# A change to a kernel

A Trainium2 kernel in raw Bass. Each change is traced through the code before it is run; then its result is given, and at the end why.

## The inputs

From the reference program:

~~~python
D_MODEL = 1024
BATCH = 1
SEQ = 256
DEPTH = 2
HEAD_DIM = 64
N_HEADS = D_MODEL // HEAD_DIM
H_DSA = N_HEADS // 2
H_FOX = N_HEADS - H_DSA
D_LATENT = D_MODEL // 8
H_IDX = 8
D_IDX = 64
TOPK_MAX = 256
Q_BLOCK = 128
D_FF = ((8 * D_MODEL // 3 + 127) // 128) * 128
N_BUCKETS = 32
MAX_DISTANCE = 128
EPS = 1e-6
NEG = -1e30
kernel_name = 'hybrid_dsa_fox_macaron'
_drawn_inputs = setup_inputs
def setup_inputs(seed: int = 0) -> dict:
    key = jax.random.key(seed)
    ks = jax.random.split(key, 20)
    in_width = H_DSA * HEAD_DIM + D_LATENT + H_IDX * D_IDX + D_IDX + H_IDX + 3 * H_FOX * HEAD_DIM + H_FOX
    f32 = jnp.float32
    def nrm(k, shape, fan_in):
        return jax.random.normal(k, shape, f32) * (fan_in ** -0.5)
    def gain(k, shape):
        return 1.0 + 0.05 * jax.random.normal(k, shape, f32)
    return {
        'x': jax.random.normal(ks[0], (BATCH, SEQ, D_MODEL), f32),
        'ffn1_norm': gain(ks[1], (DEPTH, D_MODEL)),
        'ffn1_gate': nrm(ks[2], (DEPTH, D_MODEL, D_FF), D_MODEL),
        'ffn1_up': nrm(ks[3], (DEPTH, D_MODEL, D_FF), D_MODEL),
        'ffn1_down': nrm(ks[4], (DEPTH, D_FF, D_MODEL), D_FF),
        'mix_norm': gain(ks[5], (DEPTH, D_MODEL)),
        'w_in': nrm(ks[6], (DEPTH, D_MODEL, in_width), D_MODEL),
        'b_forget': 2.0 + 3.0 * jax.random.uniform(ks[7], (DEPTH, H_FOX), f32),
        'ckv_norm': gain(ks[8], (DEPTH, D_LATENT)),
        'w_uk': nrm(ks[9], (DEPTH, D_LATENT, H_DSA, HEAD_DIM), D_LATENT),
        'w_uv': nrm(ks[10], (DEPTH, D_LATENT, H_DSA, HEAD_DIM), D_LATENT),
        'w_out': nrm(ks[11], (DEPTH, D_MODEL, D_MODEL), D_MODEL),
        'ffn2_norm': gain(ks[12], (DEPTH, D_MODEL)),
        'ffn2_gate': nrm(ks[13], (DEPTH, D_MODEL, D_FF), D_MODEL),
        'ffn2_up': nrm(ks[14], (DEPTH, D_MODEL, D_FF), D_MODEL),
        'ffn2_down': nrm(ks[15], (DEPTH, D_FF, D_MODEL), D_FF),
        'rel_bias': 0.5 * jax.random.normal(ks[16], (N_BUCKETS, H_DSA), f32),
        'final_norm': gain(ks[17], (D_MODEL,)),
    }
def setup_inputs(seed=0):
    import zlib
    import numpy as np
    out = dict(_drawn_inputs(seed))
    spreads = {}
    factors = {}
    for name, (base, spread) in spreads.items():
        noise = np.random.default_rng([zlib.crc32(name.encode()), seed]).standard_normal(out[name].shape)
        drawn = base * np.exp(spread * noise) if base else spread * noise
        out[name] = __import__('jax').numpy.asarray(drawn.astype(out[name].dtype))
    for name, factor in factors.items():
        out[name] = (out[name] * factor).astype(out[name].dtype)
    return out
~~~

## The kernel

This version passes the check below. Parts that the changes do not touch are left out, as marked.

~~~python
from contextlib import ExitStack
import numpy as np
import concourse.bass as bass
from concourse import mybir
F32 = mybir.dt.float32
F32R = mybir.dt.float32r
BF16 = mybir.dt.bfloat16
ALU = mybir.AluOpType
ACT = mybir.ActivationFunctionType
P = 128
D = 1024
S = 256
S3 = 3 * P
DEPTH = 2
NB = S // P
KT = D // P
HD = 64
NH = 8
TOPK = S // 4
DFF = ((8 * D // 3 + P - 1) // P) * P
NF = DFF // P
NBUCKET = 32
MAXDIST = 128
EPS = 1e-6
NEG = -1e30
TAKEN = -3e38
LOWEST = -3.4e38
SCALE = HD ** -0.5
W_SCALE = NH ** -0.5
UNIT = 1024
FRONT = 2 * UNIT
CHUNK = 3 * UNIT
MIXC = 12
LC = 2 * NF + MIXC
NCHUNK = DEPTH * LC
TAB = 384
TINY = 8
KW = HD + 2 * NH
MIX_USED = [(KT * (P + KW), TINY), (FRONT, UNIT), (FRONT, UNIT), (FRONT, UNIT), (FRONT, UNIT), (FRONT, UNIT),
            (FRONT, TINY), (FRONT, UNIT), (UNIT, TINY), (FRONT, UNIT), (FRONT, UNIT), (UNIT, UNIT)]
NEXT = [(MIX_USED[0], MIX_USED[1][0]), ((FRONT, UNIT), FRONT)] * (DEPTH - 1) + [(MIX_USED[0], MIX_USED[1][0]), ((0, 0), 0)]
KI, QI, KA, QA, FX = 0, 1, 5, 9, 13
NFEAT = 21
NQI = KA - QI
NWIDE = 8
NTILE = 1 + NFEAT - QA - NWIDE
G_FFN1, G_MIX, G_FFN2, G_CKV, G_BF = 0, KT, 2 * KT, 3 * KT, 3 * KT + 1
NG = G_BF + NH
C_ID = 0
C_GN = C_ID + P
C_CM = C_GN + DEPTH * NG
C_NC = C_CM + S
C_U = C_NC + S3
NC = C_U + NB * S
C_OH = NC
def trunk(nc, x, stream, final_gain, consts, rel_bias, out, table):
    with ExitStack() as ctx:
        def sb(name, shape, dt=F32):
            return ctx.enter_context(nc.sbuf_tensor(name, shape, dt))
        def sems(names):
            return [ctx.enter_context(nc.semaphore(n)) for n in names.split()]
# ... lines 62 to 64 left out
        X = sb("X", [P, NB, D])
# ... lines 66 to 78 left out
        sig = sb("sig", [P, 2, S])
        hg = sb("hg", [P, 2, S])
# ... lines 81 to 88 left out
        val = sb("val", [P, NB, D])
# ... lines 90 to 115 left out
        prT = sb("prT", [P, 2, S3])
# ... lines 117 to 119 left out
        ohi = sb("ohi", [P, KT, S], F32R)
        olo = sb("olo", [P, KT, S], F32R)
        warm = sb("warm", [P, NB])
        spare = sb("spare", [P, 2 * NB])
        ident = cst[:, C_ID:C_ID + P]
        gains_all = cst[:, C_GN:C_CM].rearrange("p (l g) -> p l g", l=DEPTH)
        cmask = cst[:, C_CM:C_CM + S]
        noncausal = cst[:, C_NC:C_NC + S3]
        tri = cst[:, C_U:C_U + NB * S].rearrange("p (b t) -> p b t", b=NB)
        onehot = decay[0:NBUCKET, 0, :]
        rb = decay[0:NBUCKET, 1, 0:NH]
        onehot_r = ohi[0:NBUCKET, 0:2, :].rearrange("p a t -> p (a t)")[:, 0:TAB]
        rbhi, rblo = (olo[0:NBUCKET, 0, i * NH:(i + 1) * NH] for i in range(2))
        tab = prT[0:NH, 0, :]
        ps = ctx.enter_context(nc.psum_tensor("ps", [P, 8, 512], F32))
        GU = 4
        ROWS_FFN, ROWS_MIX = 2, 7
        CB = 2
        KIB = 0
        TABB = 3
        WARMB = 3
        WFB = 3
        SUM = 1
        LOGB, TURNB, PVB, FILLB, VALB = 6, 5, 4, 2, 0
        NPAIR = NH
        TILEB = 5, 4, 3, 2
        tlo = [t[:, i, :] for t in (ur, ht) for i in range(2)]
        tsum = [val[:, i // 2, D // 2 + i % 2 * S:D // 2 + (i % 2 + 1) * S] for i in range(4)]
        front_in, back_in = sems("front_in0 front_in1"), sems("back_in0 back_in1")
        lead_in, x_in = sems("lead_in0 lead_in1 lead_in2"), sems("x_in0 x_in1")
# ... lines 150 to 175 left out
        tr_mm, prT_out, pv_mm = sems("tr_mm prT_out pv_mm")
        rinv_out, prn_out, othi_out, otlo_out = sems("rinv_out prn_out othi_out otlo_out")
        (fin_out,) = sems("fin_out")
        def chunk(l, k, i=0):
            return l * LC + i * 2 + k
        def arrivals(l, k, i=0):
            return (l * (LC // 2) + i + (k // 2 + 1)) * 16
        def front_arrivals(l, k, i=0):
            return arrivals(l, k, i) if k % 2 else (l * (LC // 2) + i + k // 2) * 16
# ... lines 185 to 191 left out
            def load_front(s, i):
                sp.dma_start(raw[:, s, 0:FRONT], stream[bass.ds(i * 2 + s, 1), :, 0:FRONT].rearrange(
                    "a p n -> (a p) n")).then_inc(front_in[s], 16)
            def load_back(s, i):
                sp.dma_start(raw[:, s, FRONT:CHUNK], stream[bass.ds(i * 2 + s, 1), :, FRONT:CHUNK].rearrange(
                    "a p n -> (a p) n")).then_inc(back_in[s], 16)
            def reload(i):
                for s in range(2):
                    sp.wait_ge(w_front, (i * 2 + s - 1) * 2)
                    load_front(s, i)
                    sp.wait_ge(w_back, i * 2 + s - 1)
                    load_back(s, i)
# ... lines 204 to 217 left out
        def _(pool):
# ... lines 219 to 221 left out
            def power(n):
                for b in range(NB):
                    pool.wait_ge(ms_out, n * NB + b + 1)
                    nc.gpsimd.tensor_tensor(rstd[:, b:b + 1], ms[:, b:b + 1], mhalf[:, b:b + 1],
                                            ALU.pow).then_inc(rstd_out, 1)
            def split_front(l, m, half):
                k = NF + m
                s, at = k % 2, slice(half * UNIT, (half + 1) * UNIT)
                pool.wait_ge(w_front, chunk(l, k) * 2 + half)
                pool.wait_ge(hi_front, chunk(l, k) * 2 + (half + 1))
                nc.gpsimd.tensor_tensor(wlo[:, s, at], raw[:, s, at], whi[:, s, at].bitcast(F32),
                                        ALU.subtract).then_inc(w_front, 1)
            def split_back(l, m):
                k = NF + m
                s, at = k % 2, slice(FRONT, CHUNK)
                pool.wait_ge(w_back, chunk(l, k))
                pool.wait_ge(hi_back, chunk(l, k) + 1)
                nc.gpsimd.tensor_tensor(wlo[:, s, at], raw[:, s, at], whi[:, s, at].bitcast(F32),
                                        ALU.subtract).then_inc(w_back, 1)
            def scale(l, t0, t1):
                for t in range(t0, t1):
                    pool.wait_ge(tsum_out, l * NWIDE + (t + 1))
                    nc.gpsimd.tensor_tensor(feat[:, QA + t, :], tsum[t % 4], rows[:, :], ALU.mult).then_inc(scaled_out, 1)
            def share(l, hh):
                n, s = l * 2 * NH + hh + 1, hh % 4
                pool.wait_ge(pr_out, n)
                nc.gpsimd.tensor_tensor(rinv[:, :, hh], rsum[:, :, hh], mone[:, :], ALU.pow).then_inc(rinv_out, 1)
                pool.wait_ge(rinv_out, n)
                for b, at, m in ((0, slice(0, P), P), (1, slice(P, S3), S)):
                    t = nc.gpsimd.tensor_tensor(pr[:, s, at], pr[:, s, at], rinv[:, b, hh:hh + 1].to_broadcast([P, m]),
                                                ALU.mult)
                t.then_inc(prn_out, 1)
# ... lines 254 to 257 left out
            pool.wait_ge(rb_set, 2)
            nc.gpsimd.tensor_tensor(rblo, rb, rbhi.bitcast(F32), ALU.subtract).then_inc(rb_set, 1)
            up = slice(UNIT, FRONT)
            pool.wait_ge(lead_in[2], 16)
# ... lines 262 to 266 left out
            LAST = DEPTH * 3
# ... lines 268 to 297 left out
        def _(act):
            def split_front(l, k, i=0, used=FRONT):
                act.wait_ge(front_in[k % 2], front_arrivals(l, k, i))
                for at in (slice(0, used // 2), slice(used // 2, used)):
                    nc.scalar.copy(whi[:, k % 2, at], raw[:, k % 2, at]).then_inc(hi_front, 1)
            def split_back(l, k, i=0, used=UNIT):
                act.wait_ge(back_in[k % 2], arrivals(l, k, i))
                nc.scalar.copy(whi[:, k % 2, FRONT:FRONT + used],
                               raw[:, k % 2, FRONT:FRONT + used]).then_inc(hi_back, 1)
            def squares(n, b):
                act.wait_ge(x_ready, n * (2 * NB) + (2 * b + 2))
                nc.scalar.activation(xn[:, b, :], X[:, b, :], ACT.Square,
                                     accum_out=ss[:, b:b + 1]).then_inc(ss_out, 1)
            def norm(n, g, l, first=False):
                squares(n, 0)
                if first:
# ... lines 314 to 323 left out
            def ffn(l, phase):
                k0 = phase * (NF + MIXC)
                def step(f, i=0, back=UNIT, front=FRONT):
                    s, n = f % 2, l * (2 * NF) + i * 2 + (phase * NF + f)
                    bank = GU + 2 * s
                    if f > 0:
                        act.wait_ge(gate_mm, n + 1)
                        nc.scalar.copy(glo[:, s, :], ps[:, bank, S:2 * S]).then_inc(glo_out, 1)
                    act.wait_ge(hg_out, n + 1)
                    nc.scalar.activation(sig[:, s, :], hg[:, s, :], ACT.Sigmoid).then_inc(sig_out, 1)
                    if 0 < f < NF - 1:
                        act.wait_ge(front_done, n + 1)
                        nc.scalar.copy(ulo[:, s, :], ps[:, bank + 1, S:2 * S]).then_inc(ulo_out, 1)
                    act.wait_ge(h_out, n + 1)
                    nc.scalar.copy(hhi[:, s, :], hf[:, s, :]).then_inc(hhi_out, 1)
                    if back:
                        if f > 0:
# ... lines 341 to 362 left out
            def mix(l):
                def front(m):
                    split_front(l, NF + m, used=MIX_USED[m][0] if m < MIXC else FRONT)
                def back(m):
                    split_back(l, NF + m, used=MIX_USED[m][1] if m < MIXC else UNIT)
                def probs(hh):
                    act.wait_ge(lg_out, l * 2 * NH + hh + 1)
                    t = hh % 4
                    if hh >= 4:
                        act.wait_ge(tr_mm, l * 2 * NH + hh - 3)
                    nc.scalar.activation(pr[:, t, 0:P], lg[:, t, 0:P], ACT.Exp, bias=nm[:, t, 0:1],
                                         scale=-1.0, accum_out=rsum[:, 0, hh:hh + 1])
                    nc.scalar.activation(pr[:, t, P:S3], lg[:, t, P:S3], ACT.Exp, bias=nm[:, t, 1:2],
                                         scale=-1.0, accum_out=rsum[:, 1, hh:hh + 1]).then_inc(pr_out, 1)
                def out_high(p):
                    act.wait_ge(pv_mm, l * NPAIR + p + 1)
                    nc.scalar.copy(ohi[:, p, :], ps[:, PVB, 0:S]).then_inc(othi_out, 1)
                def query_out(j):
                    act.wait_ge(feat_mm, l * NFEAT + j + 1)
                    nc.scalar.copy(feat[:, j, :], ps[:, GU + j % 2, 0:S]).then_inc(qi_out, 1)
                if l == 0:
                    act.wait_ge(table_out, 32)
                    skew = table[:, P - 1:P - 1 + P * (TAB - 1)].rearrange("h (p y) -> p h y", y=TAB - 1)
                    act.dma_start(bias[:, :, :], skew[:, :, 0:S]).then_inc(bias_in, 16)
                    act.dma_start(fgain[:, :], final_gain).then_inc(fgain_in, 16)
                back(1)
                act.wait_ge(ct_out, l + 1)
                nc.scalar.activation(csq, ct, ACT.Square).then_inc(csq_out, 1)
                query_out(QI)
# ... lines 392 to 410 left out
                def relu_head(h):
                    act.wait_ge(idx_mm, l * NH + h + 1)
                    if h >= 4:
                        act.wait_ge(score_out, l * NH + h - 3)
                    nc.scalar.activation(relu[:, h % 4, :], ps[:, (6, 2)[h // 2 % 2] + h % 2, 0:S3], ACT.Relu,
                                         scale=SCALE * W_SCALE).then_inc(relu_out, 1)
                def key_out(j):
                    act.wait_ge(feat_mm, l * NFEAT + j + 1)
                    nc.scalar.copy(feat[:, j, :], ps[:, GU + j % 2, 0:S]).then_inc(ka_out, 1)
                def tile_low(t):
                    act.wait_ge(feat_mm, l * NFEAT + (QA + t + 1))
                    nc.scalar.copy(tlo[t % 4], ps[:, TILEB[t % 4], S:2 * S]).then_inc(tlo_out, 1)
                relu_head(0)
                relu_head(1)
# ... lines 425 to 436 left out
                for b in range(NB):
                    nc.scalar.copy(val[:, b, 0:D // 2], ps[:, b, :]).then_inc(va_out, 1)
                back(3)
                front(4)
                tile_low(0)
                back(4)
                tile_low(1)
                tile_low(2)
                front(5)
                tile_low(3)
                back(5)
                tile_low(4)
                tile_low(5)
                front(6)
                tile_low(6)
                back(6)
                tile_low(7)
                for p in range(NPAIR + 2):
                    if p >= 2:
                        out_high(p - 2)
                    if p < NPAIR:
                        probs(2 * p)
                        probs(2 * p + 1)
                    if p == 0:
                        act.wait_ge(feat_mm, l * NFEAT + (FX + 5))
                        front(7)
                        act.wait_ge(feat_mm, l * NFEAT + (FX + 6))
                        back(7)
                    if p == 1:
                        act.wait_ge(feat_mm, l * NFEAT + NFEAT)
                        front(8)
                        back(8)
                    if p == 3:
                        act.wait_ge(vf_mm, l * 2 * 4 + 2 * 2)
                        front(9)
                    if p == 4:
                        act.wait_ge(vf_mm, l * 2 * 4 + 2 * 4)
                        for b in range(NB):
                            nc.scalar.mul(val[:, b, D // 2:D], ps[:, VALB + b, :], rstd[:, b:b + 1]).then_inc(vf_out, 1)
                        back(9)
                    if p == 5:
# ... lines 478 to 519 left out
        def _(pe):
            def three(out_, a, b, start, stop):
                nc.tensor.matmul(out_, a[0], b[0], start=start, stop=False)
                nc.tensor.matmul(out_, a[0], b[1], start=False, stop=False)
                return nc.tensor.matmul(out_, a[1], b[0], start=False, stop=stop)
            def wide(bank, a, k):
                nc.tensor.matmul(ps[:, bank, :], a[0], xboth[:, k, :], start=k == 0, stop=False)
                return nc.tensor.matmul(ps[:, bank, 0:S], a[1], xhi[:, k, :], start=False, stop=k == KT - 1)
            def first(pairs, n):
                for k in range(KT):
                    pe.wait_ge(xhi_out, n + k + 1)
                    for out_, a in pairs:
                        nc.tensor.matmul(out_, a(k)[0], xhi[:, k, :], start=k == 0, stop=False)
                        nc.tensor.matmul(out_, a(k)[1], xhi[:, k, :], start=False, stop=False)
                for k in range(KT):
                    pe.wait_ge(xlo_out, n + k + 1)
                    last = [nc.tensor.matmul(out_, a(k)[0], xlo[:, k, :], start=False, stop=k == KT - 1)
                            for out_, a in pairs]
                return last
            def idle(n):
                for _ in range(n):
                    nc.tensor.matmul(ps[:, WARMB, 0:S], chi[:, 0:P], chi[:, :], start=True, stop=True)
            def lead(n):
                def lead_w(part, g, k):
                    return part[:, 0, g * UNIT + k * P:g * UNIT + (k + 1) * P]
                def gate_low(k):
                    nc.tensor.matmul(ps[:, 0, 0:S], lead_w(wlo, 0, k), xhi[:, k, :], start=False, stop=False)
# ... lines 547 to 571 left out
            def relative_bias():
                pe.wait_ge(rb_set, 3)
                nc.tensor.matmul(ps[0:NH, TABB, 0:TAB], rbhi, onehot_r, start=True, stop=False)
                nc.tensor.matmul(ps[0:NH, TABB, 0:TAB], rblo, onehot_r, start=False, stop=True).then_inc(tab_mm, 1)
            def w(s, at, n):
                return whi[:, s, at:at + n], wlo[:, s, at:at + n]
            def xt(k, b=None):
                at = slice(0, S) if b is None else slice(b * P, (b + 1) * P)
                return xhi[:, k, at], xlo[:, k, at]
            def front_here(l, k, i=0, half=1):
                pe.wait_ge(w_front, chunk(l, k, i) * 2 + (half + 1))
            def back_here(l, k, i=0):
                pe.wait_ge(w_back, chunk(l, k, i) + 1)
            def norm(n):
                for b in range(NB):
                    for k in range(KT):
                        if k % 4 == 0:
                            pe.wait_ge(x_ready, n * (2 * NB) + (2 * b + k // 4 + 1))
                        t = nc.tensor.transpose(ps[:, 4 + k // 2, S * (k % 2) + b * P:S * (k % 2) + (b + 1) * P],
                                                X[:, b, k * P:(k + 1) * P], ident)
                        if b == NB - 1 and k % 2 == 1:
                            t.then_inc(xt_mm, 1)
                    if n == 0:
                        idle((8, 2)[b])
            def spread(bank):
                for b in range(NB):
                    t = nc.tensor.matmul(ps[:, bank, b * P:(b + 1) * P], ones[:, :], diag[:, b, :], start=True, stop=True)
                return t
            def spread_rows(n, bank):
                pe.wait_ge(diag_out, n + 1)
                spread(bank).then_inc(rows_mm, 1)
# ... lines 603 to 634 left out
                def down(f, i=0):
                    s, n = f % 2, l * (2 * NF) + i * 2 + (phase * NF + f)
                    back_here(l, k0 + f, i)
                    pe.wait_ge(hlo_out, n + 1)
                    for b in range(NB):
                        h = (hhi[:, s, b * P:(b + 1) * P], hlo[:, s, b * P:(b + 1) * P])
                        for j in range(2):
                            t = three(ps[:, 2 * b + j, :], h, w(s, FRONT + j * 512, 512), f == 0, f == NF - 1)
                            if f == NF - 1 and (b, j) != (1, 1):
                                t.then_inc(acc_mm, 1)
                    t.then_inc(back_done, 1)
# ... lines 646 to 660 left out
            def mix(l):
                def front(m, half=1):
                    front_here(l, NF + m, 0, half)
                    return m % 2
                def back(m):
                    back_here(l, NF + m)
                    return m % 2
                def tile(j, s, at, midway=None, bank=GU):
                    if QI + 2 <= j < QA:
                        pe.wait_ge(qi_out, l * NQI + (j - 2))
                    elif j >= QA + NWIDE + 2:
                        pe.wait_ge(feat_out, l * NTILE + (j - QA - NWIDE))
                    elif j >= QA + NWIDE:
                        pe.wait_ge(tsum_out, l * NWIDE + (j - QA - 1))
                    for k in range(KT):
                        if midway and k == KT // 2:
                            midway()
                        t = three(ps[:, bank + j % 2, 0:S], w(s, at + k * P, P), xt(k), k == 0, k == KT - 1)
                    t.then_inc(feat_mm, 1)
                def wide_tile(t, s, at):
                    if t < 2:
                        pe.wait_ge(ka_out, l * (QA - KA) + (t + 3))
                    elif t < 4:
                        pe.wait_ge(relu_out, l * NH + NH)
                    else:
                        pe.wait_ge(tsum_out, l * NWIDE + (t - 3))
                    for k in range(KT):
                        u = wide(TILEB[t % 4], w(s, at + k * P, P), k)
                    u.then_inc(feat_mm, 1)
                def value(u, b, s, at):
                    for kk in range(2):
                        t = three(ps[:, VALB + b, :], xt(2 * u + kk, b), w(s, at + kk * 512, 512),
                                  2 * u + kk == 0, 2 * u + kk == KT - 1)
                    t.then_inc(vf_mm, 1)
                def project(k, b, s, at):
                    a = ohi[:, k, b * P:(b + 1) * P], olo[:, k, b * P:(b + 1) * P]
                    for j in range(2):
                        t = three(ps[:, 2 * b + j, :], a, w(s, at + j * 512, 512), k == 0, k == KT - 1)
                        if k == KT - 1 and j == 0:
                            t.then_inc(acc_mm, 1)
                    t.then_inc(wo_mm, 1)
                def logits(p):
                    g, h2 = divmod(p, NH // 2)
                    q, key = (QA + h2, KA + h2) if g == 0 else (FX + 2 * h2, FX + 2 * h2 + 1)
                    if p:
                        pe.wait_ge(lg_out, l * 2 * NH + 2 * p)
                    if g and h2 < 2:
                        pe.wait_ge(scaled_out, l * NWIDE + (6 + 2 * h2))
                    elif g:
                        pe.wait_ge(feat_out, l * NTILE + (2 * h2 - 1))
                    for i in range(2):
                        if g == 0:
                            nc.tensor.matmul(ps[:, LOGB + i, 0:S3], nident[:], drop[:], start=True, stop=True)
                    for i in range(2):
                        rows = slice(HD * i, HD * i + HD)
                        nc.tensor.matmul(ps[:, LOGB + i, 0:P], feat[rows, q, 0:P], feat[rows, key, 0:P],
                                         start=g == 1, stop=True, skip_group_check=True)
                    for i in range(2):
                        rows = slice(HD * i, HD * i + HD)
                        nc.tensor.matmul(ps[:, LOGB + i, P:S3], feat[rows, q, P:S], feat[rows, key, :],
                                         start=g == 1, stop=True, skip_group_check=True).then_inc(qk_mm, 1)
                def turn(hh):
                    pe.wait_ge(prn_out, l * 2 * NH + (hh + 1))
                    if hh:
                        pe.wait_ge(prT_out, l * 2 * NH + hh)
                    for j in range(3):
                        t = nc.tensor.transpose(ps[:, TURNB, j * P:(j + 1) * P], pr[:, hh % 4, j * P:(j + 1) * P], ident)
                    t.then_inc(tr_mm, 1)
                def attend(p):
                    pe.wait_ge(prT_out, l * 2 * NH + (2 * p + 2))
                    if p:
                        pe.wait_ge(otlo_out, l * NPAIR + p)
                    if p == NH // 2:
                        pe.wait_ge(vf_out, l * NB + NB)
                    for i in range(2):
                        v = slice((2 * p + i) * HD, (2 * p + i + 1) * HD)
                        nc.tensor.matmul(ps[i * HD:(i + 1) * HD, PVB, 0:S], val[:, 0, v], prT[:, i, 0:S],
                                         start=True, stop=False)
                    for i in range(2):
                        v = slice((2 * p + i) * HD, (2 * p + i + 1) * HD)
                        t = nc.tensor.matmul(ps[i * HD:(i + 1) * HD, PVB, P:S], val[:, 1, v], prT[:, i, S:S3],
                                             start=False, stop=True)
                    t.then_inc(pv_mm, 1)
                def token_major():
                    pe.wait_ge(wft_out, l + 1)
                    for b in range(NB):
                        t = nc.tensor.matmul(ps[:, WFB, b * 2 * NH:(b + 1) * 2 * NH], wft[:, b * P:(b + 1) * P],
                                             ident[0:2 * NH, 0:2 * NH], start=True, stop=True)
                    t.then_inc(wf_mm, 1)
                    pe.wait_ge(csq_out, l + 1)
                    for b in range(NB):
                        t = nc.tensor.matmul(ps[:, CB, b:b + 1], csq[:, b * P:(b + 1) * P], ones[:, 0:1],
                                             start=True, stop=True)
                    t.then_inc(css_mm, 1)
                def latent_rows():
                    pe.wait_ge(cdiag_out, l + 1)
                    spread(CB).then_inc(crows_mm, 1)
# ... lines 758 to 771 left out
                def index(h2, bank):
                    pe.wait_ge(qi_out, l * NQI + (h2 + 1))
                    if h2 >= 2:
                        pe.wait_ge(relu_out, l * NH + 2 * (h2 - 1))
                    for i in range(2):
                        rows = slice(HD * i, HD * i + HD)
                        nc.tensor.matmul(ps[:, bank + i, 0:P], feat[rows, QI + h2, 0:P], feat[rows, KI, 0:P],
                                         start=True, stop=True)
                    for i in range(2):
                        rows = slice(HD * i, HD * i + HD)
                        nc.tensor.matmul(ps[:, bank + i, P:S3], feat[rows, QI + h2, P:S], feat[rows, KI, :],
                                         start=True, stop=True).then_inc(idx_mm, 1)
                pe.wait_ge(feat_out, l * NTILE + 1)
                pe.wait_ge(cn_out, l + 1)
                pe.wait_ge(z_out, l + 1)
                def key(j):
                    if j < KA + 2:
                        pe.wait_ge(qi_out, l * NQI + (j - 2))
                    else:
                        pe.wait_ge(ka_out, l * (QA - KA) + (j - KA - 1))
                    three(ps[:, GU + j % 2, 0:S], w(s, UNIT + (j - KA) * P, P), (chi[:, :], clo[:, :]),
                          True, True).then_inc(feat_mm, 1)
                index(0, 6)
                index(1, 2)
# ... lines 796 to 820 left out
                pe.wait_ge(va_out, l * NB + NB)
                pe.wait_ge(ka_out, (l + 1) * (QA - KA))
                pe.wait_ge(scaled_out, l * NWIDE + (FX - QA))
                logits(0)
                tile(FX + 4, front(5), UNIT, bank=FILLB)
                tile(FX + 5, back(5), FRONT, bank=FILLB)
                logits(1)
                tile(FX + 6, front(6, 0), 0, bank=FILLB)
                turn(0)
                tile(FX + 7, front(6), UNIT, bank=FILLB)
                turn(1)
                logits(2)
                attend(0)
                s = front(7)
                value(0, 0, s, 0)
                value(0, 1, s, 0)
                turn(2)
                value(1, 0, s, UNIT)
                turn(3)
                logits(3)
                attend(1)
                value(1, 1, s, UNIT)
                back(7)
                value(2, 0, s, FRONT)
                turn(4)
                value(2, 1, s, FRONT)
                turn(5)
                logits(4)
                attend(2)
                s = front(8)
                value(3, 0, s, 0)
                turn(6)
                value(3, 1, s, 0)
                turn(7)
                logits(5)
                attend(3)
                s = front(9)
                pe.wait_ge(otlo_out, l * NPAIR + 1)
                pe.wait_ge(vf_out, l * NB + NB)
                project(0, 0, s, 0)
                project(0, 1, s, 0)
                turn(8)
                pe.wait_ge(otlo_out, l * NPAIR + 2)
                project(1, 0, s, UNIT)
                turn(9)
                logits(6)
                attend(4)
                project(1, 1, s, UNIT)
                back(9)
                pe.wait_ge(otlo_out, l * NPAIR + 3)
                project(2, 0, s, FRONT)
                turn(10)
                project(2, 1, s, FRONT)
                turn(11)
                logits(7)
                attend(5)
                s = front(10)
                pe.wait_ge(otlo_out, l * NPAIR + 4)
                project(3, 0, s, 0)
                project(3, 1, s, 0)
                turn(12)
                pe.wait_ge(otlo_out, l * NPAIR + 5)
                project(4, 0, s, UNIT)
                turn(13)
                project(4, 1, s, UNIT)
                attend(6)
                back(10)
                pe.wait_ge(otlo_out, l * NPAIR + 6)
                project(5, 0, s, FRONT)
                turn(14)
                project(5, 1, s, FRONT)
                turn(15)
                s = front(11)
                pe.wait_ge(otlo_out, l * NPAIR + 7)
                project(6, 0, s, 0)
                attend(7)
                project(6, 1, s, 0)
                back(11)
                pe.wait_ge(otlo_out, l * NPAIR + 8)
                project(7, 0, s, FRONT)
                project(7, 1, s, FRONT)
            pe.wait_ge(zero_set, 1)
            idle(19)
            pe.wait_ge(id_in, 16)
            pe.wait_ge(ones_set, 1)
            for l in range(DEPTH):
                norm(l * 3)
                ffn(l, 0)
# ... lines 909 to 913 left out
        def _(dve):
            def split_front(l, k, i=0, used=FRONT, halves=(0, 1)):
                for half in halves:
                    s, at = k % 2, slice(half * (used // 2), (half + 1) * (used // 2))
                    dve.wait_ge(hi_front, chunk(l, k, i) * 2 + (half + 1))
                    nc.vector.tensor_tensor(wlo[:, s, at], raw[:, s, at], whi[:, s, at].bitcast(F32),
                                            ALU.subtract).then_inc(w_front, 1)
            def split_back(l, k, i=0, used=UNIT):
                s, at = k % 2, slice(FRONT, FRONT + used)
                dve.wait_ge(hi_back, chunk(l, k, i) + 1)
                nc.vector.tensor_tensor(wlo[:, s, at], raw[:, s, at], whi[:, s, at].bitcast(F32),
                                        ALU.subtract).then_inc(w_back, 1)
            def wait_apart(sem_, value, column=0):
                dve.wait_ge(sem_, value)
                nc.vector.memset(spare[:, column:column + 1], 0.0)
            def mean(n, b):
                dve.wait_ge(ss_out, n * NB + b + 1)
                nc.vector.tensor_scalar(ms[:, b:b + 1], ss[:, b:b + 1], 1.0 / D, EPS, ALU.mult, ALU.add
                                        ).then_inc(ms_out, 1)
            def norm(n, g, l, k, bank, first=False):
                if first:
                    for i in range(2):
# ... lines 936 to 939 left out
                    nc.vector.tensor_tensor(wlo[:, 0, 0:UNIT], raw[:, 0, 0:UNIT], whi[:, 0, 0:UNIT].bitcast(F32),
                                            ALU.subtract).then_inc(w_front, 1)
                for t in range(KT):
                    if t % 2 == 0:
                        dve.wait_ge(xhi_out, n * KT + (t + 2))
                    nc.vector.scalar_tensor_tensor(
                        out=xlo[:, t, :], in0=ps[:, 4 + t // 2, S * (t % 2):S * (t % 2) + S],
                        scalar=gains_all[:, l, g + t:g + t + 1], in1=xhi[:, t, :].bitcast(F32),
                        op0=ALU.mult, op1=ALU.subtract).then_inc(xlo_out, 1)
                mean(n, 0)
                if first:
# ... lines 951 to 965 left out
            def residual(b, j, factor):
                at = slice(j * 512, (j + 1) * 512)
                nc.vector.scalar_tensor_tensor(out=X[:, b, at], in0=ps[:, 2 * b + j, :], scalar=factor,
                                               in1=X[:, b, at], op0=ALU.mult, op1=ALU.add).then_inc(x_ready, 1)
            def ffn(l, phase):
                k0 = phase * (NF + MIXC)
                def step(f, i=0, back=UNIT, front=FRONT):
                    s, n = f % 2, l * (2 * NF) + i * 2 + (phase * NF + f)
                    dve.wait_ge(gate_mm, n + 1)
                    if f == 0:
                        nc.vector.tensor_tensor(hg[:, s, :], ps[:, 0, 0:S], rows[:, :], ALU.mult).then_inc(hg_out, 1)
                    else:
                        m, bank = l * (2 * NF - 2) + i * 2 + (phase * (NF - 1) + f), GU + 2 * s
                        dve.wait_ge(glo_out, m)
                        nc.vector.tensor_tensor(gsum[:, s, :], ps[:, bank, 0:S], glo[:, s, :], ALU.add).then_inc(gsum_out, 1)
                        dve.wait_ge(gsum_out, m)
                        nc.vector.tensor_tensor(hg[:, s, :], gsum[:, s, :], rows[:, :], ALU.mult).then_inc(hg_out, 1)
                    dve.wait_ge(hg_out, n + 1)
                    nc.vector.tensor_tensor(ur[:, s, :], hg[:, s, :], rows[:, :], ALU.mult).then_inc(ur_out, 1)
                    dve.wait_ge(sig_out, n + 1)
                    dve.wait_ge(ur_out, n + 1)
                    nc.vector.tensor_tensor(ht[:, s, :], ur[:, s, :], sig[:, s, :], ALU.mult).then_inc(ht_out, 1)
                    dve.wait_ge(front_done, n + 1)
                    if f in (0, NF - 1):
# ... lines 990 to 1019 left out
            def mix(l):
                def front(m, halves=(0, 1)):
                    split_front(l, NF + m, used=MIX_USED[m][0] if m < MIXC else FRONT, halves=halves)
                def back(m):
                    split_back(l, NF + m, used=MIX_USED[m][1] if m < MIXC else UNIT)
                def take(r0, r1):
                    ats = slice(0, P), slice(P, S3)
                    for r in range(r0, r1):
# ... lines 1028 to 1034 left out
                        for b in range(NB):
                            wait_apart(top_step, n + (b + 1), NB + b)
                            nc.vector.match_replace(score[:, ats[b]], top8[:, b, :], score[:, ats[b]], TAKEN
                                                    ).then_inc(top_step, 1)
                def maxima(hh):
                    g, h = divmod(hh, NH)
                    s, bank = hh % 4, LOGB + hh % 2
                    if hh == NH:
                        dve.wait_ge(decay_set, 2 * l + 2)
                    wait_apart(qk_mm, l * 2 * NH + (hh + 1), hh % 4)
                    for b, at, n in ((0, slice(0, P), P), (1, slice(P, S3), S)):
                        add = bias[:, h, S - n:S] if g == 0 else decay[:, h, at]
                        t = nc.vector.tensor_tensor_reduce(lg[:, s, at], ps[:, bank, at], add, -SCALE, -LOWEST,
                                                           ALU.add, ALU.min, nm[:, s, b:b + 1])
                    t.then_inc(lg_out, 1)
                def turned(hh):
                    dve.wait_ge(tr_mm, l * 2 * NH + (hh + 1))
                    nc.vector.tensor_copy(prT[:, hh % 2, :], ps[:, TURNB, 0:S3]).then_inc(prT_out, 1)
                def out_low(p):
                    dve.wait_ge(othi_out, l * NPAIR + (p + 1))
                    nc.vector.tensor_tensor(olo[:, p, :], ps[:, PVB, 0:S], ohi[:, p, :].bitcast(F32), ALU.subtract
                                            ).then_inc(otlo_out, 1)
                def tile_out(j, bank=GU):
                    dve.wait_ge(feat_mm, l * NFEAT + j + 1)
                    nc.vector.tensor_tensor(feat[:, j, :], ps[:, bank + j % 2, 0:S], rows[:, :], ALU.mult
                                            ).then_inc(feat_out, 1)
                def tile_sum(t):
                    if t >= 4:
                        dve.wait_ge(scaled_out, l * NWIDE + (t - 3))
                    dve.wait_ge(tlo_out, l * NWIDE + (t + 1))
                    nc.vector.tensor_tensor(tsum[t % 4], ps[:, TILEB[t % 4], 0:S], tlo[t % 4], ALU.add
                                            ).then_inc(tsum_out, 1)
                dve.wait_ge(const_in, 16)
                dve.wait_ge(c_mm, l + 1)
                nc.vector.tensor_tensor(ct, ps[:, CB, 0:S], rows[:, :], ALU.mult).then_inc(ct_out, 1)
                dve.wait_ge(feat_mm, l * NFEAT + KI + 1)
                nc.vector.tensor_copy(wft, ps[HD:KW, KIB, 0:S]).then_inc(wft_out, 1)
                for half in (slice(0, HD), slice(HD, P)):
                    t = nc.vector.tensor_tensor(feat[half, KI, :], ps[0:HD, KIB, 0:S], rows[0:HD, :], ALU.mult)
# ... lines 1074 to 1095 left out
                dve.wait_ge(lz_out, l + 1)
                nc.vector.tensor_tensor(logf[:], mz[:], lz[:], ALU.subtract).then_inc(logf_out, 1)
                front(2, (1,))
                dve.wait_ge(crows_mm, l + 1)
# ... lines 1100 to 1133 left out
                back(5)
                tile_sum(6)
                dve.wait_ge(w_front, chunk(l, NF + 6) * 2)
                front(6, (0,))
                tile_sum(7)
                front(6, (1,))
                back(6)
                dve.wait_ge(bias_in, 16)
                for p in range(NPAIR + 2):
                    if p < NPAIR:
                        maxima(2 * p)
                        maxima(2 * p + 1)
                    if p >= 2:
                        out_low(p - 2)
                    if p == 0:
                        tile_out(FX + 4, FILLB)
                        front(7)
                        tile_out(FX + 5, FILLB)
                    if p == 1:
                        back(7)
                        tile_out(FX + 6, FILLB)
                        turned(0)
                        tile_out(FX + 7, FILLB)
                        turned(1)
                    if p == 2:
                        front(8)
# ... lines 1160 to 1166 left out
                        if p == 4:
                            front(9, (1,))
                        if p == 6:
                            front(10, (1,))
                        turned(2 * p - 1)
                    if p == 5:
                        back(9)
                    if p == 6:
                        back(10)
                    if p == 7:
                        front(11)
                        back(11)
                    if p == 8:
                        front(12)
                back(12)
                dve.wait_ge(acc_mm, l * 8 + 4)
                residual(0, 0, 1.0)
                dve.wait_ge(wo_mm, l * 2 * KT + (2 * KT - 1))
                residual(0, 1, 1.0)
                dve.wait_ge(acc_mm, l * 8 + 5)
                residual(1, 0, 1.0)
                dve.wait_ge(wo_mm, l * 2 * KT + 2 * KT)
                residual(1, 1, 1.0)
            nc.vector.memset(ones[:], 1.0).then_inc(ones_set, 1)
            nc.vector.memset(chi[:].bitcast(F32), 0.0).then_inc(zero_set, 1)
            dve.wait_ge(id_in, 16)
# ... lines 1193 to 1204 left out
            def first_half(b):
                dve.wait_ge(ss_out, n * NB + 2 * b + 1)
                nc.vector.tensor_scalar(part[:, b:b + 1], ssh[:, b, 0:1], 1.0 / D, EPS, ALU.mult, ALU.add
                                        ).then_inc(part_out, 1)
            def whole(b):
                dve.wait_ge(ss_out, n * NB + 2 * b + 2)
                dve.wait_ge(part_out, b + 1)
                nc.vector.scalar_tensor_tensor(out=ms[:, b:b + 1], in0=ssh[:, b, 1:2], scalar=1.0 / D,
                                               in1=part[:, b:b + 1], op0=ALU.mult, op1=ALU.add).then_inc(ms_out, 1)
            def close(b):
                dve.wait_ge(rstd_out, n * NB + b + 1)
                nc.vector.scalar_tensor_tensor(out=xn[:, b, 0:512], in0=X[:, b, 0:512], scalar=rstd[:, b:b + 1],
                                               in1=fgain[:, 0:512], op0=ALU.mult, op1=ALU.mult).then_inc(fin_out, 1)
# ... lines 1218 to 1226 left out
def bucket(dist):
    dist, exact = max(dist, 0), NBUCKET // 2
    if dist < exact:
        return dist
    ratio = MAXDIST // exact
    steps = sum(dist ** exact >= exact ** exact * ratio ** k for k in range(1, exact + 1))
    return min(exact + steps, NBUCKET - 1)
def shape_constants():
    c = np.zeros((P, NC + TAB), np.float32)
    row, col = np.arange(P)[:, None], np.arange(P)[None, :]
    c[:, C_ID:C_ID + P] = row == col
    c[:, C_CM + P:C_CM + S] = np.where(col > row, np.float32(NEG), np.float32(0))
    c[:, C_NC:C_NC + P] = c[:, C_NC + 2 * P:C_NC + S3] = col > row
    for b in range(NB):
        c[:, C_U + b * S:C_U + (b + 1) * S] = b * P + row <= np.arange(S)[None, :]
    for y in range(TAB):
        c[bucket(2 * P - 1 - y), C_OH + y] = 1
    return c
def by_k(w, n):
    layers, k, cols = w.shape
    return w.reshape(layers, k // P, P, cols // n, n).transpose(0, 3, 2, 1, 4).reshape(layers, cols // n, P, -1)
# ... lines 1248 to 1250 left out
    for name, at in (("ffn1", 0), ("ffn2", NF + MIXC)):
# ... lines 1252 to 1256 left out
    at = np.cumsum([0, hw, P, NH * HD, HD, NH, hw, hw, hw, NH])
# ... lines 1258 to 1293 left out
def kernel(**inputs):
    import concourse.bacc as bacc
    from concourse.bass_utils import run_bass_kernel_spmd
    arrays = lay_out({k: np.asarray(v) for k, v in inputs.items()})
    nc = bacc.Bacc("TRN2", target_bir_lowering=False, num_devices=1)
    args = [nc.dram_tensor(k, v.shape, F32, kind="ExternalInput").ap() for k, v in arrays.items()]
    out = nc.dram_tensor("out", (NB, P, D), F32, kind="ExternalOutput").ap()
    table = nc.dram_tensor("table", (NH, P * TAB), F32, kind="Internal").ap()
    trunk(nc, *args, out, table)
    r = run_bass_kernel_spmd(nc, [arrays], core_ids=[0])
    return r.results[0]["out"].reshape(1, S, D)
~~~

## The check

Each version is built for the chip and then run in the instruction-level simulator with its race detector on. The run must end, and the outputs must be finite and agree with the reference within bounds. A version can fail by a data race, a semaphore race, a deadlock, NaN or inf, wrong values, a read of memory that it has not written, or a refusal by the build. The simulator fills memory that was never written with NaN and refuses most reads of bytes that still belong to an earlier tile.

## Change 1, to the kernel above

~~~diff
--- before.py
+++ after.py
@@ -131,6 +131,7 @@
         onehot_r = ohi[0:NBUCKET, 0:2, :].rearrange("p a t -> p (a t)")[:, 0:TAB]
         rbhi, rblo = (olo[0:NBUCKET, 0, i * NH:(i + 1) * NH] for i in range(2))
         tab = prT[0:NH, 0, :]
+        turned_at = [prT[:, i, :] for i in range(2)] + [t[:, :, :].rearrange("p a t -> p (a t)")[:, 0:S3] for t in (sig, hg)]
         ps = ctx.enter_context(nc.psum_tensor("ps", [P, 8, 512], F32))
         GU = 4
         ROWS_FFN, ROWS_MIX = 2, 7
@@ -375,8 +376,8 @@
                     nc.scalar.activation(pr[:, t, P:S3], lg[:, t, P:S3], ACT.Exp, bias=nm[:, t, 1:2],
                                          scale=-1.0, accum_out=rsum[:, 1, hh:hh + 1]).then_inc(pr_out, 1)
                 def out_high(p):
-                    act.wait_ge(pv_mm, l * NPAIR + p + 1)
-                    nc.scalar.copy(ohi[:, p, :], ps[:, PVB, 0:S]).then_inc(othi_out, 1)
+                    act.wait_ge(pv_mm, l * NPAIR + p // 2 * 2 + 2)
+                    nc.scalar.copy(ohi[:, p, :], ps[:, PVB, p % 2 * S:p % 2 * S + S]).then_inc(othi_out, 1)
                 def query_out(j):
                     act.wait_ge(feat_mm, l * NFEAT + j + 1)
                     nc.scalar.copy(feat[:, j, :], ps[:, GU + j % 2, 0:S]).then_inc(qi_out, 1)
@@ -452,11 +453,12 @@
                 back(6)
                 tile_low(7)
                 for p in range(NPAIR + 2):
-                    if p >= 2:
-                        out_high(p - 2)
                     if p < NPAIR:
                         probs(2 * p)
                         probs(2 * p + 1)
+                    if p % 2 and p > 1:
+                        out_high(p - 3)
+                        out_high(p - 2)
                     if p == 0:
                         act.wait_ge(feat_mm, l * NFEAT + (FX + 5))
                         front(7)
@@ -728,18 +730,19 @@
                     t.then_inc(tr_mm, 1)
                 def attend(p):
                     pe.wait_ge(prT_out, l * 2 * NH + (2 * p + 2))
-                    if p:
+                    if p and p % 2 == 0:
                         pe.wait_ge(otlo_out, l * NPAIR + p)
                     if p == NH // 2:
                         pe.wait_ge(vf_out, l * NB + NB)
+                    at = p % 2 * S
                     for i in range(2):
                         v = slice((2 * p + i) * HD, (2 * p + i + 1) * HD)
-                        nc.tensor.matmul(ps[i * HD:(i + 1) * HD, PVB, 0:S], val[:, 0, v], prT[:, i, 0:S],
-                                         start=True, stop=False)
+                        nc.tensor.matmul(ps[i * HD:(i + 1) * HD, PVB, at:at + S], val[:, 0, v],
+                                         turned_at[p % 2 * 2 + i][:, 0:S], start=True, stop=False)
                     for i in range(2):
                         v = slice((2 * p + i) * HD, (2 * p + i + 1) * HD)
-                        t = nc.tensor.matmul(ps[i * HD:(i + 1) * HD, PVB, P:S], val[:, 1, v], prT[:, i, S:S3],
-                                             start=False, stop=True)
+                        t = nc.tensor.matmul(ps[i * HD:(i + 1) * HD, PVB, at + P:at + S], val[:, 1, v],
+                                             turned_at[p % 2 * 2 + i][:, S:S3], start=False, stop=True)
                     t.then_inc(pv_mm, 1)
                 def token_major():
                     pe.wait_ge(wft_out, l + 1)
@@ -830,7 +833,6 @@
                 tile(FX + 7, front(6), UNIT, bank=FILLB)
                 turn(1)
                 logits(2)
-                attend(0)
                 s = front(7)
                 value(0, 0, s, 0)
                 value(0, 1, s, 0)
@@ -838,6 +840,7 @@
                 value(1, 0, s, UNIT)
                 turn(3)
                 logits(3)
+                attend(0)
                 attend(1)
                 value(1, 1, s, UNIT)
                 back(7)
@@ -846,13 +849,13 @@
                 value(2, 1, s, FRONT)
                 turn(5)
                 logits(4)
-                attend(2)
                 s = front(8)
                 value(3, 0, s, 0)
                 turn(6)
                 value(3, 1, s, 0)
                 turn(7)
                 logits(5)
+                attend(2)
                 attend(3)
                 s = front(9)
                 pe.wait_ge(otlo_out, l * NPAIR + 1)
@@ -864,7 +867,6 @@
                 project(1, 0, s, UNIT)
                 turn(9)
                 logits(6)
-                attend(4)
                 project(1, 1, s, UNIT)
                 back(9)
                 pe.wait_ge(otlo_out, l * NPAIR + 3)
@@ -873,27 +875,28 @@
                 project(2, 1, s, FRONT)
                 turn(11)
                 logits(7)
+                attend(4)
                 attend(5)
                 s = front(10)
                 pe.wait_ge(otlo_out, l * NPAIR + 4)
                 project(3, 0, s, 0)
+                turn(12)
                 project(3, 1, s, 0)
-                turn(12)
+                turn(13)
                 pe.wait_ge(otlo_out, l * NPAIR + 5)
                 project(4, 0, s, UNIT)
-                turn(13)
+                turn(14)
                 project(4, 1, s, UNIT)
-                attend(6)
+                turn(15)
                 back(10)
                 pe.wait_ge(otlo_out, l * NPAIR + 6)
                 project(5, 0, s, FRONT)
-                turn(14)
+                attend(6)
+                attend(7)
                 project(5, 1, s, FRONT)
-                turn(15)
                 s = front(11)
                 pe.wait_ge(otlo_out, l * NPAIR + 7)
                 project(6, 0, s, 0)
-                attend(7)
                 project(6, 1, s, 0)
                 back(11)
                 pe.wait_ge(otlo_out, l * NPAIR + 8)
@@ -1049,10 +1052,10 @@
                     t.then_inc(lg_out, 1)
                 def turned(hh):
                     dve.wait_ge(tr_mm, l * 2 * NH + (hh + 1))
-                    nc.vector.tensor_copy(prT[:, hh % 2, :], ps[:, TURNB, 0:S3]).then_inc(prT_out, 1)
+                    nc.vector.tensor_copy(turned_at[hh % 4], ps[:, TURNB, 0:S3]).then_inc(prT_out, 1)
                 def out_low(p):
                     dve.wait_ge(othi_out, l * NPAIR + (p + 1))
-                    nc.vector.tensor_tensor(olo[:, p, :], ps[:, PVB, 0:S], ohi[:, p, :].bitcast(F32), ALU.subtract
+                    nc.vector.tensor_tensor(olo[:, p, :], ps[:, PVB, p % 2 * S:p % 2 * S + S], ohi[:, p, :].bitcast(F32), ALU.subtract
                                             ).then_inc(otlo_out, 1)
                 def tile_out(j, bank=GU):
                     dve.wait_ge(feat_mm, l * NFEAT + j + 1)
@@ -1143,7 +1146,8 @@
                     if p < NPAIR:
                         maxima(2 * p)
                         maxima(2 * p + 1)
-                    if p >= 2:
+                    if p % 2 and 1 < p < NPAIR:
+                        out_low(p - 3)
                         out_low(p - 2)
                     if p == 0:
                         tile_out(FX + 4, FILLB)
@@ -1176,8 +1180,9 @@
                     if p == 7:
                         front(11)
                         back(11)
-                    if p == 8:
-                        front(12)
+                out_low(NPAIR - 2)
+                out_low(NPAIR - 1)
+                front(12)
                 back(12)
                 dve.wait_ge(acc_mm, l * 8 + 4)
                 residual(0, 0, 1.0)
~~~

### Trace

1. Hunks in order.
- `turned_at`: four [128, 384] views: prT rows 0 and 1, then the first 384 of 512 columns of `sig` and `hg`.
- `out_high(p)`: waits `pv_mm` for the whole pair, reads bank PVB=4 at columns 0:256 or 256:512.
- ACT loop: probs first; at p = 3, 5, 7, 9 it calls out_high(p-3), out_high(p-2).
- `attend`: `otlo_out` wait only for even p, output at `p % 2 * S`, moving operands from `turned_at`.
- PE order: attends paired after logits(3), (5), (7) and after project(5,0); turns 12 to 15 move earlier.
- `turned` writes slot hh % 4; `out_low` reads the matching half of bank 4.
- DVE loop: out_low pairs at p = 3, 5, 7 and after the loop, then front(12).

2. Are the new operands legal? `sig` and `hg` are [P, 2, S] F32, so the merged view is 512 contiguous columns, cut to 384. VectorE writes fp32 SBUF from PSUM; TensorE reads fp32 SBUF for both operands, as with prT. An attend output is 256 columns, ending at 512 for odd p, inside one 2 KiB bank. This is legal.

3. Could slots 2 and 3 clash with the feed-forward users of `sig` and `hg`? Before the mix, ACT writes `sig` and reads `hg` in the sigmoid, and DVE waits `sig_out >= n + 1` in every step. DVE's own reads precede turned(2) with many semaphore waits between. After the mix, DVE writes `hg` behind `gate_mm`, which PE raises after attend(7), and ACT writes `sig` behind `hg_out`. Definitions of ct, csq and wft are among the omitted lines; nothing printed places them on these bytes.

4. Slot reuse. turned(4) overwrites slot 0 after `tr_mm >= 5`. PE issues attend(0), attend(1) before turn(4), and the Trainium skill's TensorE page says MATMULs complete in program order. For hh=8, turn(8) follows attend(2) and attend(3). For hh=12, turn(12) follows attend(4) and attend(5). turns 12 to 15 fill four distinct slots before attend(6) and attend(7). Each is closed by PE order plus the `tr_mm` wait.

5. Accumulation bits in bank 4. attend(1) begins with start=True on columns 256:512 and clears bits over the whole bank in its quadrants. attend(0) has by then issued its start=False matmuls, so no partial sum is still open there; the data in columns 0:256 stay, since only bits are cleared. Within one attend, i=0 uses quadrants 0-1 and i=1 quadrants 2-3. Values are right.

6. Does anything deadlock? PE needs prT_out 4 for attend(1): DVE does turned(2), turned(3) in trip p=2, ahead of out_low(0). logits(3) needs lg_out 6, given by maxima(5) in p=2. In p=3, probs(7) needs tr_mm 4, met by turn(3); out_high(0) needs pv_mm 2, met by attend(1). attend(2) needs otlo_out 2, supplied by DVE p=3; attend(3) needs prT_out 8, from turned(7) in p=4.

7. The later trips. attend(4) needs otlo_out 4, from DVE p=5, itself fed by attend(3). attend(5) needs prT_out 12, DVE p=6. project(3,0) waits otlo_out 4, already reached. turn(14) needs prT_out 14, DVE p=7, whose out_low(4), out_low(5) need othi_out 6 from ACT p=7 after pv_mm 6. turn(15) needs prT_out 15, DVE p=8. attend(6) needs otlo_out 6, met; attend(7) needs prT_out 16. project(6,0) waits otlo_out 7, given after the DVE loop once ACT p=9 has copied. No cycle appears in printed lines; ACT's front(10) to back(12) positions are omitted.

8. Is PE's next write into bank 4 behind both readers? attend(2) waits `otlo_out >= 2`, and out_low(1) itself waited othi_out 2, so both readers of the pair are done. attend(3) needs no wait of its own, because its half was released by the same value. That hazard is covered.

9. Now the two readers against each other. ACT at p=3 runs out_high(0): `ps[:, PVB, 0:S]`, othi_out becomes 1, then out_high(1): `ps[:, PVB, S:2S]`, othi_out becomes 2. Both wait for the same pv_mm 2, so the second copy follows at once. DVE out_low(0) has `dve.wait_ge(othi_out, l * NPAIR + (p + 1))`, value 1 for l=0, and then reads `ps[:, PVB, 0:S]`.

10. Is out_low(0) ordered with out_high(1)? Value 1 says only that out_high(0) finished. out_high(1) waits for nothing from DVE. Before the change the next out_high waited for a pv_mm raised by an attend behind `otlo_out >= p`, so DVE had finished with bank 4. That chain is gone for odd p. The columns differ, but bank 4 and all 128 partitions coincide.

11. Does a read against a read count? The PSUM page says any two engines on one bank and quadrant collide, ScalarE read with VectorE read included, also at disjoint columns, and asks for ordering by bank and quadrant. The printed norm follows this: `if t % 2 == 0: dve.wait_ge(xhi_out, n * KT + (t + 2))` holds DVE until both halves of the bank are copied. tile_sum likewise waits `tlo_out`.

12. Can timing hide it? DVE reaches out_low(0) right after maxima(7), while ACT still has probs(6) and probs(7) ahead of out_high(0). DVE is therefore normally parked on othi_out 1 and starts its read just as out_high(1) reads the same bank. The same pattern recurs for pairs (2,3), (4,5) and (6,7), the last after both loops.

13. Weighing: slots, accumulation bits and the semaphore chains hold, and the arithmetic is unchanged. The fault met first is the bank-4 overlap of out_low(even) on VectorE with out_high(odd) on ScalarE, unordered and likely to overlap at every pair. The remaining doubt is whether the detector counts two reads of a bank. The forecast is a data race reported as a PSUM bank conflict.

Verdict before the run: it fails with a data race (chance of passing: 14 in 100).

### Result

The version failed with a data race.

~~~text
PsumBankConflict: PSUM bank conflict (core 0): DVE READ(ps) and the earlier Activation READ(ps) both use PSUM bank 4, partitions 0-31, and nothing orders them: the earlier instruction is Activation instruction #256 and engine DVE is only synchronized with Activation instructions through #255.
Prior Instruction I-701 : ACT TensorCopy wait:S[pv_mm]>=2 out=[dt.float32r@ohi_set+256:[[2048, 128], [1, 256]]] in=[dt.float32@ps_set+2304:[[4096, 128], [1, 256]]]  update:S[othi_out]++1
Current Instruction I-5164 : DVE TensorTensor wait:S[othi_out]>=1 out=[dt.float32r@olo_set:[[2048, 128], [1, 256]]] in=[dt.float32@ps_set+2048:[[4096, 128], [1, 256]], dt.float32@ohi_set:[[2048, 128], [1, 256]]] op=AluOpType.subtract  update:S[otlo_out]++1
~~~

## Trying a fix

Step 10 found this fault: ACT I-701 is out_high(1), waiting pv_mm 2 and reading bank 4 at 2304; DVE I-5164 is out_low(0), reading at 2048 behind othi_out 1. The repair makes out_low await the pair's second othi_out increment.

~~~diff
--- before.py
+++ after.py
@@ -1055,5 +1055,5 @@
                     nc.vector.tensor_copy(turned_at[hh % 4], ps[:, TURNB, 0:S3]).then_inc(prT_out, 1)
                 def out_low(p):
-                    dve.wait_ge(othi_out, l * NPAIR + (p + 1))
+                    dve.wait_ge(othi_out, l * NPAIR + (p // 2 * 2 + 2))
                     nc.vector.tensor_tensor(olo[:, p, :], ps[:, PVB, p % 2 * S:p % 2 * S + S], ohi[:, p, :].bitcast(F32), ALU.subtract
                                             ).then_inc(otlo_out, 1)
~~~

Both low reads of a pair now follow both high copies, and the next pair's first attend still waits for both low results. ACT issues the two copies together with no DVE wait between, so the larger count should not deadlock. The values 2, 4, 6 and 8 per layer are all reached. The remaining risk is a second fault in the longer use of sig and hg or around the omitted lines. Chance of passing: 88 in 100.

The patched version passed the check.

The run confirms that the new count ends the conflict and deadlocks nowhere. It was in the simulator; the patched version was not run on a chip. The patch cures the fault: it changes the wait only for even `p`, since `p // 2 * 2 + 2` equals the old `p + 1` for odd `p`. It gives up only the overlap of the even low read with the odd high copy, and keeps the paired attends and four slots.

## Why change 1 failed

The Trainium skill's PSUM page decides it: two engines must not touch one bank and quadrant at once, two reads at disjoint columns included. Before the change `attend(1)` waited for `otlo_out` 1, so `out_high(1)` followed `out_low(0)`. On a chip the results could be wrong if the reads overlap: in that page's tests such reads raised the collision error and mostly returned wrong data. This kernel on a chip was not run.

The trace in hindsight. Steps 9 and 10 decided it, and step 11 supplied the rule for reads.

Step 12 is false in "the last after both loops": ACT runs `out_high(6)` and `out_high(7)` in trip p=9, inside its loop of ten trips; only DVE's `out_low(6)` and `out_low(7)` follow a loop. Step 7 had this right, and the finding does not depend on it.

The result settles step 13's doubt: the detector does count two reads. Steps 3, 6 and 7 rest partly on omitted lines (`ct` and `csq`, the calls of `turned` for even heads from `turned(2)` on, ACT's later fronts). The patched version keeps the slots and the PE order and passes the check.

To carry over. When results that share one PSUM bank are read by both ACT and DVE, check that each DVE read is ordered, before or after, with every ACT access to the same bank and quadrant, not merely with the copy of its own columns. Where ACT's next copy waits for nothing from DVE, as here, DVE's wait has to cover that copy too.
